# A change to a kernel

A Trainium2 kernel in Tile. Each change is traced through the code before it is run; then its result is given, and at the end why.

## The inputs

From the reference program:

~~~python
D_MODEL = 2048
BATCH = 1
SEQ = 256
DEPTH = 2
DEC_BATCH = 8
DEC_SEQ = 8
PAST_LEN = 1024
PAGE_SIZE = 128
N_META = 16
N_MIXERS = 2
N_HGRN_LAYERS = (DEPTH + 1) // 2
N_SWA_LAYERS = DEPTH // 2
HGRN_EXPAND = 128
HGRN_WIDTH = D_MODEL
HGRN_HEADS = HGRN_WIDTH // HGRN_EXPAND
HGRN_DK = HGRN_EXPAND
HGRN_DV = HGRN_WIDTH // HGRN_HEADS
HGRN_CHUNK = 64
SWA_HEAD_DIM = 64
SWA_Q_HEADS = D_MODEL // SWA_HEAD_DIM
SWA_KV_HEADS = SWA_Q_HEADS // 8
SWA_GROUP = SWA_Q_HEADS // SWA_KV_HEADS
SWA_WIDTH = SWA_Q_HEADS * SWA_HEAD_DIM
SWA_KV_WIDTH = SWA_KV_HEADS * SWA_HEAD_DIM
SWA_SCALE = SWA_HEAD_DIM ** -0.5
WINDOW = 128
SWA_BLOCK = 128
DEEPNORM_ALPHA = (2.0 * DEPTH) ** 0.25
DEEPNORM_BETA = (8.0 * DEPTH) ** -0.25
LN_EPS = 1e-5
RMS_EPS = 1e-6
kernel_name = 'hybrid_hgrn2_swa_sink_deepnorm_step'
_drawn_inputs = setup_inputs
def setup_inputs(seed: int = 0) -> dict:
    key = jax.random.key(seed)
    ks = jax.random.split(key, 16)
    nrm = jax.random.normal
    f32 = jnp.float32
    swa_in_width = 2 * SWA_WIDTH + 2 * SWA_KV_WIDTH
    return {
        'x_prompt': nrm(ks[0], (BATCH, SEQ, D_MODEL), f32),
        'x_sample': nrm(ks[1], (DEC_BATCH, DEC_SEQ, D_MODEL), f32),
        'state_hgrn': 0.5 * nrm(ks[2], (N_HGRN_LAYERS, DEC_BATCH, HGRN_HEADS, HGRN_DK, HGRN_DV), f32),
        'cache_swa_k': nrm(ks[3], (N_SWA_LAYERS, DEC_BATCH, WINDOW, SWA_KV_HEADS, SWA_HEAD_DIM), f32),
        'cache_swa_v': nrm(ks[4], (N_SWA_LAYERS, DEC_BATCH, WINDOW, SWA_KV_HEADS, SWA_HEAD_DIM), f32),
        'meta_tokens': nrm(ks[5], (N_META, D_MODEL), f32),
        'hgrn_w_in': nrm(ks[6], (N_HGRN_LAYERS, D_MODEL, 4 * HGRN_WIDTH), f32) * D_MODEL ** -0.5,
        'hgrn_lb_logits': 0.1 * nrm(ks[7], (DEPTH + 1, HGRN_WIDTH), f32),
        'hgrn_norm_w': 1.0 + 0.02 * nrm(ks[8], (N_HGRN_LAYERS, HGRN_HEADS, HGRN_DV), f32),
        'hgrn_w_out': nrm(ks[9], (N_HGRN_LAYERS, HGRN_WIDTH, D_MODEL), f32) * (HGRN_WIDTH ** -0.5 * DEEPNORM_BETA),
        'swa_w_in': nrm(ks[10], (N_SWA_LAYERS, D_MODEL, swa_in_width), f32) * D_MODEL ** -0.5,
        'swa_sinks': 0.5 * nrm(ks[11], (N_SWA_LAYERS, SWA_Q_HEADS), f32),
        'swa_w_out': nrm(ks[12], (N_SWA_LAYERS, SWA_WIDTH, D_MODEL), f32) * (SWA_WIDTH ** -0.5 * DEEPNORM_BETA),
        'ln_g': 1.0 + 0.02 * nrm(ks[13], (DEPTH, D_MODEL), f32),
        'ln_b': 0.02 * nrm(ks[14], (DEPTH, D_MODEL), f32),
    }
def setup_inputs(seed=0):
    import zlib
    import numpy as np
    out = dict(_drawn_inputs(seed))
    spreads = {}
    factors = {}
    for name, (base, spread) in spreads.items():
        noise = np.random.default_rng([zlib.crc32(name.encode()), seed]).standard_normal(out[name].shape)
        drawn = base * np.exp(spread * noise) if base else spread * noise
        out[name] = __import__('jax').numpy.asarray(drawn.astype(out[name].dtype))
    for name, factor in factors.items():
        out[name] = (out[name] * factor).astype(out[name].dtype)
    return out
~~~

## The kernel

This version passes the check below. Parts that the changes do not touch are left out, as marked.

~~~python
import math
from contextlib import ExitStack
import numpy as np
import concourse.bass as bass
import concourse.tile as tile
from concourse import mybir
from concourse.masks import make_identity
F32 = mybir.dt.float32
F32R = mybir.dt.float32r
U8 = mybir.dt.uint8
AF = mybir.ActivationFunctionType
ALU = mybir.AluOpType
AX = mybir.AxisListType
PSUM = bass.MemoryType.PSUM
P = 128
D = 2048
KT = D // P
# ... lines 18 to 22 left out
TY = T - TM
# ... lines 24 to 27 left out
KC = 4
NKC = KT // KC
BIG = 1e30
def level_masks():
# ... lines 32 to 66 left out
                            else:
                                ok = s // 8 == c // 8
                    m[p, 480 + blk * 128 + j * 32 + c] = ok
# ... lines 70 to 77 stand in the diff
    dist = (i + 16) - a
    f[:, 8:152] = np.where((dist >= 0) & (dist < 128), 0.0, -BIG)
    b = np.arange(256)[None, :]
# ... lines 81 to 85 left out
    for q in range(2):
        kb, kt = np.divmod(np.arange(64)[None, :], 8)
        f[:, 536 + 64 * q:600 + 64 * q] = np.where((kb == 4 * q + i // 32) & (kt <= t), 0.0, -BIG)
    return f
class Stream:
# ... lines 91 to 100 left out
    def add(self, tiles, kouter=False, last_first=True):
# ... lines 102 to 110 left out
    def spawn(self, g):
        self.side.append([self.tick, g])
    def raw(self, n, eng=None):
        e = self.e
        while self.nr < min(n, len(self.cseq)):
            t, kc = self.cseq[self.nr]
            rk = t.get("rk", 2)
            if kc % rk == 0:
                r = t.get("pool", e.wraw).tile([P, rk * KC, P], F32, tag="raw", name=f"raw_{t['name']}_{kc}")
                src = t["w"][kc * KC * P:(kc + rk) * KC * P, t["col"]:t["col"] + P].rearrange("(k p) c -> p k c", p=P)
# ... lines 121 to 124 left out
    def conv_hi(self, n):
        e = self.e
        while self.nh < min(n, len(self.cseq)):
            t, kc = self.cseq[self.nh]
            self.raw(self.nh + 1)
            hi = e.wcv.tile([P, KC, P], F32R, tag="whi", name=f"whi_{t['name']}_{kc}")
# ... lines 131 to 133 left out
    def conv(self, n):
        e = self.e
        while self.nc < min(n, len(self.cseq)):
            t, kc = self.cseq[self.nc]
            self.conv_hi(self.nc + 1)
            lo = e.wcv.tile([P, KC, P], F32R, tag="wlo", name=f"wlo_{t['name']}_{kc}")
            hi = t.pop(("hi", kc))
            e.nc.vector.tensor_tensor(lo, t.pop(("raw", kc)), hi.bitcast(F32), op=ALU.subtract)
# ... lines 142 to 157 left out
    def run(self):
        e = self.e
        nc = e.nc
        while self.i < len(self.seq):
# ... lines 162 to 166 left out
            if "ps" not in t:
                bank, tag = t.get("bank", (e.pj, "pj"))
# ... lines 169 to 174 left out
            hi, lo = t.pop(("hl", kc))
            for kk in range(KC):
# ... lines 177 to 180 left out
                first, last = t["done"] == 1, t["done"] == KT
# ... lines 182 to 192 left out
def hybrid_trunk(tc, x_prompt, x_sample, state_hgrn, cache_k, cache_v, meta, w_in0, lb_logits, norm_w, w_out0,
# ... lines 194 to 200 left out
    with es:
        es.enter_context(tc.manual_schedule())
        pool = lambda name, bufs=1, **kw: es.enter_context(tc.tile_pool(name=name, bufs=bufs, **kw))
        cp = pool("const")
# ... lines 205 to 213 stand in the diff
            return mm.tile([P, 512], F32, tag="mm", name=name)
        xh = [xp.tile([P, TX], F32R, tag=f"xh{k}", name=f"xh{k}") for k in range(KT)]
# ... lines 216 to 222 stand in the diff
        nc.vector.memset(mhalf, -0.5)
        st = Stream(e)
        def split(hi, lo, src):
            nc.scalar.copy(hi, src)
            nc.vector.tensor_tensor(lo, src, hi.bitcast(F32), op=ALU.subtract)
# ... lines 228 to 234 left out
        hp1 = hes.enter_context(tc.tile_pool(name="hg1", bufs=1))
        hp = hes.enter_context(tc.tile_pool(name="hg2", bufs=2))
# ... lines 237 to 239 left out
        def tile_of(name, col, w, hi, lo, epi, t0=0, n=T):
            return {"name": name, "col": col, "w": w, "xh": hi, "xl": lo, "epi": epi, "t0": t0, "n": n}
        xc = {}
        def load_x(c0, n):
            t = xin.tile([P, 3, n * P], F32, tag=f"xin{c0}", name=f"xin{c0}")
            cs = slice(c0 * P, (c0 + n) * P)
# ... lines 246 to 250 left out
        def trans_x(k):
            t = xc[k]
            ps = pm(f"xT{k}")
            nc.tensor.transpose(ps[:, 80:208], t[:, 0, :], ident)
            nc.tensor.transpose(ps[:, 208:336], t[:, 1, :], ident)
            nc.tensor.transpose(ps[:, 0:80], t[0:80, 2, :], ident[0:80, 0:80])
            nc.scalar.copy(xh[k][:, 0:NP], ps[:, NS:T])
            nc.scalar.copy(xh[k][:, NP:T], ps[:, 0:NS])
            nc.vector.tensor_tensor(xl[k][:, 0:NP], ps[:, NS:T], xh[k][:, 0:NP].bitcast(F32), op=ALU.subtract)
            nc.vector.tensor_tensor(xl[k][:, NP:T], ps[:, 0:NS], xh[k][:, NP:T].bitcast(F32), op=ALU.subtract)
# ... lines 261 to 267 stand in the diff
            nc.tensor.matmul(pw[:, 0:128], ones, ones, start=True, stop=True)
        ready = {}
        hd = {}
        one = {}
        for nm, w in (("f", 384), ("qp", 448), ("iT", 384), ("at", 3 * 132), ("a32", 96), ("sq0", 256),
                      ("sq1", 256), ("qi0", 177), ("qi1", 177), ("w64", 64)):
            one[nm] = hp1.tile([P, w], F32, tag=nm, name=nm)
            nc.gpsimd.memset(one[nm], 1.0 if nm == "w64" else 0.0)
        kx, qx = [], []
        for q in range(1, 4):
# ... lines 278 to 299 stand in the diff
        e3 = ct("e3", [P, 48])
        mx = ct("mx", [P, H])
        nw = tv[:, 48:64]
        lng = [tv[:, 64:80], tv[:, 80:96]]
        lnb = [tv[:, 96:112], tv[:, 112:128]]
        def prologue():
            trans_x(3)
            yield 8
            for k in range(KC, KT):
                trans_x(k)
                yield 2 if k < 2 * KC - 1 else 4
                if k == 5:
# ... lines 312 to 316 left out
                    nc.gpsimd.dma_start(mkf[:, 0:864], masks)
                    nc.gpsimd.dma_start(cst, consts)
                if k == 12:
                    ps = pm("tv_ps")
                    nc.tensor.transpose(ps[:, :P], vecs, ident)
                    nc.vector.tensor_copy(tv, ps[:, :P])
                    nc.vector.tensor_tensor(mx, tv[:, 0:16], tv[:, 16:32], op=ALU.max)
                    nc.vector.tensor_tensor(mx, mx, tv[:, 32:48], op=ALU.max)
# ... lines 325 to 333 stand in the diff
                    nc.vector.tensor_tensor(mx, e3[:, 0:16], e3[:, 16:32], op=ALU.add)
                    nc.vector.tensor_tensor(mx, mx, e3[:, 32:48], op=ALU.add)
                    nc.vector.reciprocal(mx, mx)
                    nc.vector.tensor_tensor(lb, e3[:, 0:16], mx, op=ALU.mult)
                    nc.vector.tensor_scalar(oml, lb, -1.0, 1.0, op0=ALU.mult, op1=ALU.add)
            e.DC = 7
            while st.nc < 12:
                yield 0
            nc.vector.tensor_copy(mk, mkf[:, 0:864])
            xes.close()
            open_oh()
        def padded(dst, src, func):
            func(dst[:, 0:288], src[:, 0:288])
            func(dst[:, 288:384].rearrange("p (j w) -> p j w", w=32)[:, :, 0:16],
                 src[:, 288:336].rearrange("p (j w) -> p j w", w=16))
# ... lines 349 to 352 left out
        def epi_f(h):
            def epi(ps):
# ... lines 355 to 357 left out
                kr = hp.tile([P, 384], F32, tag="kr", name=f"kr{h}")
                d["kr"] = kr
                def chain():
                    yield 2
                    nc.vector.tensor_scalar(f, f, oml[:, h:h + 1], lb[:, h:h + 1], op0=ALU.mult, op1=ALU.add)
                    nc.vector.tensor_scalar(kr, f, -1.0, 1.0, op0=ALU.mult, op1=ALU.add)
                st.spawn(chain())
            return epi
        def epi_q(h):
            def epi(ps):
                d = head_state(h)
                padded(d["qp"], ps, lambda o, i: nc.scalar.copy(o, i))
                st.spawn(head_chain(h))
            return epi
        def epi_i(h):
# ... lines 373 to 388 stand in the diff
                d = head_state(h)
                sg = hp.tile([P, T], F32, tag="sg", name=f"sg{h}")
# ... lines 391 to 395 left out
                def chain():
                    yield 2
                    nc.vector.tensor_tensor(sg, sg, ps, op=ALU.mult)
                    ready["g", h] = True
                st.spawn(chain())
# ... lines 401 to 424 left out
        tails = {}
# ... lines 426 to 428 left out
        def head_chain(h):
            d = head_state(h)
            kr, qp, a32, sq, qi = d["kr"], d["qp"], d["a32"], d["sq"], d["qi"]
            at = d["at"].rearrange("p (b w) -> p b w", b=3)
            kk = [kr] + kx
            qq = [qp] + qx
            def level(pl, o, li, wide=True):
                k, q = kk[min(li, 3)], qq[min(li, 3)]
                for blk in range(3):
                    for j in range(4 if blk < 2 or wide else 1):
                        c = blk * 128 + j * 32
                        nc.tensor.matmul(pl[32 * j:32 * j + 32, o + blk * 32:o + blk * 32 + 32], k[:, c:c + 32],
                                         q[:, c:c + 32], start=True, stop=True, tile_position=(0, 32 * j),
                                         skip_group_check=True)
# ... lines 443 to 456 left out
            k8, q8 = kk[3], qq[3]
            fs = hp.tile([P, 8], F32, tag="fs", name=f"fs{h}")
            t8 = tot[8]
            nc.gpsimd.tensor_copy(fs[:, 0:2], t8[:, 34:36])
            nc.gpsimd.tensor_copy(fs[:, 2:8].rearrange("p (j s) -> p j s", s=2),
                                  t8[:, 36:48].rearrange("p (j s) -> p j s", s=4)[:, :, 0:2])
            w64 = d["w64"]
            nc.gpsimd.tensor_copy(w64.rearrange("p (b t) -> p b t", t=8)[:, :, 7], fs)
# ... lines 465 to 467 left out
            for s in range(2):
                nc.gpsimd.tensor_tensor(sq[:, 64:256].rearrange("p (j w) -> p j w", w=64)[:, :, 40 * s:40 * s + 8],
# ... lines 470 to 479 stand in the diff
            adv(h - 1)
            adv(h - 2)
            yield 1
            update(k8, q8, 8, t8, 272)
# ... lines 484 to 486 left out
            for li in range(4):
                pick(pa, 96 * li, li)
            adv(h - 1)
            yield 2
            t16 = tot[16][:, 16:17]
            update(k8, q8, 16, tot[16], 256, kk[1], qq[1])
            tot[32] = total(h, 16, tot[16], 256)
            nc.vector.tensor_scalar(qq[1][:, 271:272], q8[:, 271:272], t16, None, op0=ALU.mult)
# ... lines 495 to 499 left out
            t128 = hp.tile([P, 2], F32, tag="t128", name=f"t128_{h}")
            nc.vector.tensor_tensor(t128[:, 0:1], t64[:, 2:3], t64[:, 3:4], op=ALU.mult)
# ... lines 502 to 504 left out
            nc.vector.tensor_tensor(halves(kr, 0, 64, 256), halves(k64, 0, 64, 256),
                                    t64.rearrange("p (b two) -> p b two", two=2)[:, :, 1:2].to_broadcast([P, 2, 64]),
                                    op=ALU.mult)
# ... lines 508 to 514 stand in the diff
            pb = lv.tile([P, 512], F32, tag="lv", name=f"lv{h}_b")
            d["pb"] = pb
            level(pb, 0, 4, wide=False)
            for blk in range(2):
                for a in range(2):
                    c = blk * 128 + 64 * a
                    nc.tensor.matmul(pb[64 * a:64 * a + 32, 96 + blk * 32:128 + blk * 32], kk[1][:, c:c + 32],
                                     qq[1][:, c + 31:c + 63], start=True, stop=True, tile_position=(0, 64 * a),
                                     skip_group_check=True)
                for a in range(2):
                    c = blk * 128
                    nc.tensor.matmul(pb[32 * a:32 * a + 32, 160 + 64 * blk:224 + 64 * blk],
                                     kk[2][:, c + 32 * a:c + 32 * a + 32], qq[2][:, c + 63:c + 127], start=True,
                                     stop=True, tile_position=(0, 32 * a), skip_group_check=True)
# ... lines 529 to 542 stand in the diff
                nc.scalar.copy(at[64 * a:64 * a + 32, 0:2, 64 * a + 32:64 * a + 64],
                               pb[64 * a:64 * a + 32, 96:160].rearrange("p (b w) -> p b w", b=2))
            nc.scalar.copy(at[0:64, 0:2, 64:128], pb[0:64, 160:288].rearrange("p (b w) -> p b w", b=2))
            for blk in range(3):
                o = 1 if blk < 2 else 0
                nc.vector.copy_predicated(
                    at[:, blk, o:o + 128].rearrange("p (j w) -> p j w", w=32),
                    mk[:, 480 + blk * 128:608 + blk * 128].rearrange("p (j w) -> p j w", w=32),
                    a32[:, blk * 32:blk * 32 + 32].unsqueeze(1).to_broadcast([P, 4, 32]))
            V = hp1.tile([P, 3, P], F32, tag="V", name=f"V{h}")
# ... lines 553 to 571 stand in the diff
                yield 2
                adv(h - 1)
                return
# ... lines 575 to 585 left out
            adv(h)
            yield 3
            adv(h)
# ... lines 589 to 619 stand in the diff
            for s in range(2):
                for j in range(4):
                    b = 2 * j + s
                    nc.tensor.matmul(po[32 * j:32 * j + 32, 256:384], sq[:, 32 * b:32 * b + 32], s0[:, b, :],
                                     start=s == 0, stop=False, tile_position=(0, 32 * j), skip_group_check=True)
            for j, c in ((0, 145), (1, 128)):
                nc.tensor.matmul(po[32 * j:32 * j + 32, 256:384], qi[:, c:c + 32], S[:, 1, :], start=False,
                                 stop=False, tile_position=(0, 32 * j), skip_group_check=True)
            for j in (2, 3, 0, 1):
                nc.tensor.matmul(po[32 * j:32 * j + 32, 256:384], at[:, 2, 32 * j:32 * j + 32], V[:, 2, :],
                                 start=False, stop=True, tile_position=(0, 32 * j), skip_group_check=True)
            nc.tensor.matmul(po[:, 128:256], at[:, 1, 0:128], V[:, 1, :], start=True, stop=False,
                             skip_group_check=True)
            nc.tensor.matmul(po[:, 128:256], qi[:, 0:128], S[:, 0, :], start=False, stop=True, skip_group_check=True)
            nc.tensor.matmul(po[:, 0:128], at[:, 0, 0:128], V[:, 0, :], start=True, stop=True, skip_group_check=True)
# ... lines 635 to 646 left out
            pt = hd[h + 1]["pb"] if h < H - 1 else pm(f"pt{h}")
            for j in range(3):
                nc.tensor.transpose(pt[:, j * P:(j + 1) * P], osc[:, j, :], ident)
            yield
            og = hp1.tile([P, T], F32, tag="og", name=f"og{h}")
# ... lines 652 to 659 left out
            split(oh[h], ol[h], og)
        tiles = {}
        for h in range(H):
# ... lines 663 to 668 stand in the diff
            t["pool"] = wst
        st.add(first, kouter=True)
        st.add([tiles[nm, h] for h in range(1, H) for nm in "fqig"])
        st.raw(1, nc.scalar)
# ... lines 673 to 675 left out
        st.raw(4)
        load_x(4, 4)
        st.raw(8)
        load_x(8, 4)
        st.raw(10)
        load_x(12, 4)
        st.conv(1)
# ... lines 683 to 694 left out
        def epi_z(j):
            def epi(ps):
                if "z2" not in zst:
                    st.drain()
                    hes.close()
                    zp = zes.enter_context(tc.tile_pool(name="z", bufs=1))
                    zst["z2"] = zes.enter_context(tc.tile_pool(name="z2", bufs=2))
# ... lines 702 to 705 left out
        def z_chain(j, ps):
# ... lines 707 to 711 left out
            nc.vector.scalar_tensor_tensor(z, xl[j][:, 0:T].bitcast(F32), ALPHA, z, op0=ALU.mult, op1=ALU.add)
# ... lines 713 to 719 left out
            else:
                dl = zst["z2"].tile([P, T], F32, tag="dl", name=f"dl{j}")
                nc.vector.tensor_tensor(dl, z, mean, op=ALU.subtract)
                nc.vector.scalar_tensor_tensor(mean, dl, 1.0 / (j + 1), mean, op0=ALU.mult, op1=ALU.add)
                nc.scalar.activation(dl, dl, AF.Square, scale=math.sqrt(j / (j + 1.0)))
            nc.vector.tensor_tensor(xl[j], zg, xh[j].bitcast(F32), op=ALU.subtract)
            if j > 0:
                yield 1
                (nc.gpsimd if j < KT - 1 else nc.vector).tensor_tensor(m2, m2, dl, op=ALU.add)
            if j == KT - 1:
                yield from ln_stats()
        zt = [tile_of(f"z{j}", j * P, w_out0[0], oh, ol, epi_z(j)) for j in range(KT)]
        st.add(zt[:3], kouter=True)
        st.add(zt[3:])
        def ln_stats():
            mean, m2 = zst["mean"], zst["m2"]
            yield 6
            ps = pm("ln_mean")
# ... lines 738 to 741 left out
            nc.vector.tensor_tensor(dev, mean, nmb, op=ALU.add)
            nc.scalar.activation(dev, dev, AF.Square, scale=4.0)
            nc.vector.tensor_tensor(m2, m2, dev, op=ALU.add)
            yield 4
            pv = pm("ln_var")
            blks = ((0, 128), (128, 128), (256, 80))
            for j, (o, n) in enumerate(blks):
                nc.tensor.matmul(pv[0:n, j:j + 1], m2[:, o:o + n], ones[:, 0:1], start=True, stop=True,
                                 skip_group_check=True)
            rs = ct("ln_rs", [P, 3])
# ... lines 752 to 757 left out
            for j, (o, n) in enumerate(blks):
                dgs.append(zst["z2"].tile([P, P], F32, tag=f"dg{j}", name=f"dg{j}", bufs=1))
# ... lines 760 to 762 left out
            for j, (o, n) in enumerate(blks):
                nc.tensor.matmul(pb[:, o:o + n], ones[0:n, :], dgs[j][0:n, 0:n], start=True, stop=True,
                                 skip_group_check=True)
            yield 1
            nc.scalar.copy(rbc, pb[:, :T])
        def unfold(dst, ps, n0, n, name, eng=None):
# ... lines 769 to 808 left out
        def epi_k(i):
            def epi(ps):
                if i == 0:
                    st.drain()
# ... lines 813 to 817 left out
                def chain():
                    yield from unfold(kT, ps, 0, T, f"k{i}")
                    nc.sync.dma_start(ksw[64:128, :], kT[0:64, :])
                    nc.sync.dma_start(ksw[0:64, :], kT[64:128, :])
                    yield 2
                    pt = pm(f"kt{i}")
                    nc.tensor.transpose(pt[:, 0:128], kT[:, 144:272], ident)
                    nc.tensor.transpose(pt[0:64, 128:256], kT[:, 272:336], ident)
                    def spread(src, u, half):
                        q, r = 2 * i + u, slice(64 * half, 64 * half + 64)
                        split(L["kzh", q][r, :], L["kzl", q][r, :], src[r, 0:NP])
                        nc.gpsimd.tensor_copy(L["knz", q][r, :], src[r, NP:T])
                    spread(kT, 0, 0)
                    spread(kT, 1, 1)
                    yield 1
                    cs = slice(128 * i, 128 * i + 128)
                    nc.scalar.copy(L["km2"][:, cs], pt[:, 0:128])
                    nc.scalar.copy(L["ks"][:, cs], pt[0:64, 128:256])
                    if i == 1:
                        out_cache(kp_out, ks_out, cache_k, L["km2"], L["ks"])
                    yield 8
                    spread(ksw, 0, 1)
                    spread(ksw, 1, 0)
# ... lines 841 to 848 left out
        def epi_v(i):
            def epi(ps):
                vT = L["ap"].tile([P, T], F32, tag="kT", name=f"vT{i}")
                def chain():
                    yield from unfold(vT, ps, 0, T, f"v{i}")
                    pt = pm(f"vt{i}")
                    nc.tensor.transpose(pt[:, 0:128], vT[:, 16:144], ident)
                    nc.tensor.transpose(pt[:, 128:256], vT[:, 144:272], ident)
                    nc.tensor.transpose(pt[0:16, 256:384], vT[:, 0:16], ident)
                    v2 = L["ap"].tile([P, P], F32, tag="v2", name=f"v2_{i}", bufs=1)
                    nc.vector.tensor_copy(v2.rearrange("p (u t) -> p u t", u=2),
                                          vT[:, 272:336].unsqueeze(1).to_broadcast([P, 2, 64]))
                    nc.tensor.transpose(pt[:, 384:512], v2, ident)
                    yield 1
                    cs = slice(128 * i, 128 * i + 128)
                    nc.scalar.copy(L["vm1"][:, cs], pt[:, 0:128])
                    nc.scalar.copy(L["vm2"][:, cs], pt[:, 128:256])
                    nc.scalar.copy(L["vm0"][0:16, cs], pt[0:16, 256:384])
                    for u in range(2):
                        nc.scalar.copy(L["vs"][64 * u:64 * u + 64, u, cs], pt[64 * u:64 * u + 64, 384:512])
                    if i == 1:
                        out_cache(vp_out, vs_out, cache_v, L["vm2"], L["vs"][:, 0])
                    yield 1
# ... lines 872 to 922 left out
        def visit(n, qq=None):
# ... lines 924 to 929 left out
            if n < KT:
                qh, ql = qq
                kh, kl = L["kzh", n // 4], L["kzl", n // 4]
                pa = [lv.tile([P, 512], F32, tag="lv", name=f"s{c}{n}") for c in "ab"]
                for o, w, t0, k0 in ((0, 144, 0, 0), (144, 256, 128, 16)):
                    for i, (a, b) in enumerate(((ql, kh), (qh, kl), (qh, kh))):
                        for h in range(2):
                            r = halves2[h]
                            nc.tensor.matmul(pa[h][:, o:o + w], a[r, t0:t0 + 128], b[r, k0:k0 + w], start=i == 0,
                                             stop=i == 2, tile_position=(64 * h, 0), skip_group_check=True)
            j = n - 1
            if 0 <= j < KT:
                sm = L["p", j]
                p1, p2 = pm(f"p1_{j}"), pm(f"p2_{j}")
                for h in range(2):
                    nc.tensor.transpose(p1[:, 256 * h:256 * h + 128], sm[:, h, 16:144], ident)
                    nc.tensor.transpose(p1[:, 256 * h + 128:256 * h + 256], sm[:, h, 144:272], ident)
                for h in range(2):
                    nc.tensor.transpose(p2[:, 128 * h:128 * h + 128], sm[:, h, 272:400], ident)
                    nc.tensor.transpose(p2[0:16, 256 + 128 * h:384 + 128 * h], sm[:, h, 0:16], ident)
            px = None
# ... lines 951 to 957 stand in the diff
                            nc.tensor.transpose(px[:, 128 * i:128 * i + 128], cd[:, i].rearrange("p h d -> p (h d)"),
                                                ident)
                    else:
                        for i in range(3):
                            nc.tensor.transpose(px[:, 128 * i:128 * i + 128],
                                                L["sp", q, u][:, 128 * i:128 * i + 128], ident)
            po = None
            j2 = n - 2
            if j2 >= 0:
                po = pm(f"ao{j2}")
            if 0 <= j2 < KT:
                vs = slice(64 * (j2 // 4), 64 * (j2 // 4) + 64)
                t1, t2 = L["t1", j2], L["t2", j2 % 2]
                for v, t, c0, o, w in (("vm1", t1, 0, 0, 256), ("vm2", t2, 0, 128, 128), ("vm0", t2, 256, 0, 128)):
                    for h in range(2):
                        nc.tensor.matmul(po[halves2[h], o:o + w], L[v][:, vs], t[:, c0 + w * h:c0 + w * h + w],
                                         start=v == "vm1", stop=v != "vm1", tile_position=(0, 64 * h),
                                         skip_group_check=True)
# ... lines 976 to 1038 left out
        def sample_scores(q, u):
            ap = L["ap"]
            knz, qs = L["knz", q], L["qs", q]
            ps = [lv.tile([P, 512], F32, tag="lv", name=f"ss{c}{q}_{u}") for c in "ab"]
            for own in range(2):
                for i in range(4):
                    for h in range(2):
                        r = halves2[h]
                        o, w = ((0, 64)[h], 128) if not own else ((128, 0)[h], 64)
                        nc.tensor.matmul(ps[h][32 * i:32 * i + 32, o:o + w], qs[r, 4 * u + i],
                                         knz[r, :] if own else L["kzs", u][r, i], start=True, stop=True,
                                         tile_position=(64 * h, 32 * i), skip_group_check=True)
# ... lines 1051 to 1063 left out
        def epi_gg(j):
            def epi(ps):
                g = L["gp"].tile([P, TY], F32, tag="g", name=f"g1_{j}")
                def chain():
                    yield from unfold(g, ps, TM, TY, f"g{j}", eng=nc.gpsimd)
                    while L["att"]:
                        yield 0
                    if "oh1" not in L:
                        aes.close()
                        op1 = les.enter_context(tc.tile_pool(name="ohl1", bufs=1))
                        L["gs"] = res.enter_context(tc.tile_pool(name="gs", bufs=2, side="right"))
                        L["oh1"] = [op1.tile([P, TY], F32R, tag=f"ph{k}", name=f"ph{k}") for k in range(KT)]
                        L["ol1"] = [op1.tile([P, TY], F32R, tag=f"pl{k}", name=f"pl{k}") for k in range(KT)]
                    sg = L["gs"].tile([P, TY], F32, tag="gsig", name=f"gsig{j}")
                    nc.scalar.activation(sg, g, AF.Sigmoid)
                    nc.vector.tensor_tensor(g, g, L["oT"][:, j, :], op=ALU.mult)
                    yield 2
                    nc.vector.tensor_tensor(g, g, sg, op=ALU.mult)
                    split(L["oh1"][j], L["ol1"][j], g)
                    for nm, k in (("xh", "oh1"), ("xl", "ol1")):
                        gated[nm] = L[k]
                    L["ngate"] += 1
# ... lines 1086 to 1090 left out
        Y = {}
# ... lines 1092 to 1109 left out
        def open_y():
            res.close()
            yp = yes.enter_context(tc.tile_pool(name="y", bufs=1))
            Y["p2"] = yes.enter_context(tc.tile_pool(name="y2", bufs=3))
# ... lines 1114 to 1122 left out
        def epi_y(j):
            def epi(ps):
                while "z" not in Y:
                    st.step()
                def chain():
                    yield 1 + 4 * j if j < 3 else 1
                    z = Y["p2"].tile([P, 3 * P], F32, tag="z1", name=f"z1_{j}")
                    r = Y["r", j]
                    nc.vector.scalar_tensor_tensor(z[:, 0:256], r[:, 0:256], ALPHA, ps[:, 0:256], op0=ALU.mult,
                                                   op1=ALU.add)
                    nc.vector.scalar_tensor_tensor(z[:, 256:384].rearrange("p (u t) -> p u t", u=2),
                                                   r[:, 256:320].unsqueeze(1).to_broadcast([P, 2, 64]), ALPHA,
                                                   ps[:, 256:320].unsqueeze(1).to_broadcast([P, 2, 64]),
                                                   op0=ALU.mult, op1=ALU.add)
                    Y["n"] += 1
                    yield 2
                    pt = pm(f"yt{j}")
                    for b in range(3):
                        nc.tensor.transpose(pt[:, 128 * b:128 * b + 128], z[:, 128 * b:128 * b + 128], ident)
                    yield 1
                    for b in range(3):
                        o = Y["bn"][:, b, j, :] if j < KT - 1 else Y["ag"][:, b, 3:9]
                        nc.vector.bn_stats(o, pt[:, 128 * b:128 * b + 128])
                    if j == KT - 2:
                        ag = Y["ag"]
                        nc.gpsimd.memset(ag[:, :, 0:1], 128.0 * (KT - 1))
                        for b in range(3):
                            nc.vector.bn_aggr(ag[:, b, 1:3], Y["bn"][:, b, 0:KT - 1].rearrange("p c s -> p (c s)"))
                        nc.vector.tensor_scalar(ag[:, :, 2:3], ag[:, :, 2:3], 128.0 * (KT - 1), LN_EPS * D,
                                                op0=ALU.mult, op1=ALU.add)
                    if j == KT - 1:
                        stats()
                    cs = slice(128 * j, 128 * j + 128)
                    nc.vector.tensor_tensor(Y["z"][:, :, cs], pt[:, 0:256].rearrange("p (b f) -> p b f", b=2),
                                            Y["g"][:, cs].unsqueeze(1).to_broadcast([P, 2, P]), op=ALU.mult)
                    h, c = divmod(j, 8)
                    hs = slice(64 * h, 64 * h + 64)
                    nc.vector.tensor_tensor(Y["zs"][hs, 128 * c:128 * c + 128], pt[hs, 256:384], Y["g"][hs, cs],
                                            op=ALU.mult)
                st.spawn(chain())
            return epi
        def gb_parts():
# ... lines 1165 to 1172 left out
            S, M = Y["S"], Y["M"]
# ... lines 1174 to 1182 left out
            for c in range(4):
                cs = slice(512 * c, 512 * c + 512)
                hi = Y["p2"].tile([96, 512], F32R, tag="gbh", name=f"gbh{c}", bufs=1)
# ... lines 1186 to 1190 left out
        def stats():
            M, S = Y["M"], Y["S"]
# ... lines 1193 to 1204 left out
            nc.vector.scalar_tensor_tensor(z0, Y["g"][:, 0:512], nm[:, 0:1], z0, op0=ALU.mult, op1=ALU.add)
            Sv = S.rearrange("p (b c) -> p b c", b=3)[:, :, 0:10].rearrange("p b (u c) -> p b u c", u=2)
            rb = rstd.unsqueeze(2).to_broadcast([P, 3, 2])
# ... lines 1208 to 1210 left out
            nc.vector.tensor_tensor(Sv[:, :, :, 1], nmx, Sv[:, :, :, 0].bitcast(F32), op=ALU.subtract)
            pS = pm("pS")
            nc.tensor.transpose(pS[0:96, 0:128], S.bitcast(F32), ident)
# ... lines 1214 to 1216 left out
            nc.vector.scalar_tensor_tensor(z0, z0, rstd[:, 0:1], Y["b"], op0=ALU.mult, op1=ALU.add)
            nc.sync.dma_start(y_prompt[0, 0:128, 0:512], z0)
        def final_norm():
            rstd, SL = Y["rstd"], Y["SL"]
# ... lines 1221 to 1227 stand in the diff
            R = []
            for i, (b, c) in enumerate(todo):
                R.append(pools[i][0].tile([P, 512], F32, tag=pools[i][1], name=f"R{i}"))
                n = 5 if b < 2 else 10
                nc.tensor.matmul(R[i], SL[32 * b:32 * b + n, :], Y["gb"][32 * b:32 * b + n, 512 * c:512 * c + 512],
                                 start=True, stop=True, tile_position=(32 * b, 0))
            late = []
            for i, (b, c) in enumerate(todo):
                zz = part(b, c)
                if b == 1 and c:
                    r = Y["g"][:, 512 * c:512 * c + 512]
                    nc.scalar.copy(r, R[i])
                    nc.gpsimd.tensor_tensor(zz, zz, r, op=ALU.add)
                    late.append((c, zz))
                    continue
                nc.vector.scalar_tensor_tensor(zz, zz, rstd[:, b:b + 1], R[i], op0=ALU.mult, op1=ALU.add)
# ... lines 1244 to 1256 left out
        st.add(kt[:1], last_first=False)
        st.add(kt[1:] + vt + qt + gt)
        yt = [tile_of(f"y{j}", j * P, w_out1[0], None, None, epi_y(j), 0, TY) for j in range(KT)]
        def before_y(kc):
            while not gated:
                st.step()
            if "n" not in Y:
                Y["n"] = 0
                Y["p1"] = yes.enter_context(tc.tile_pool(name="y1", bufs=4))
                st.spawn(residuals())
                st.spawn(opening())
# ... lines 1268 to 1273 stand in the diff
        st.drain()
        final_norm()
        yes.close()
# ... lines 1277 to 1286 left out
def kernel(**inputs):
# ... lines 1288 to 1293 left out
    for name, a in vals:
        arrays[f"in_{name}_dram"] = a
        args.append(nc.dram_tensor(f"in_{name}_dram", a.shape, mybir.dt.from_np(a.dtype), kind="ExternalInput").ap())
    for i, (shape, dtype) in enumerate(_OUTS):
        dt = mybir.dt.from_np(np.dtype(dtype))
        args.append(nc.dram_tensor(f"out_{i}_dram", shape, dt, kind="ExternalOutput").ap())
# ... lines 1300 to 1303 left out
~~~

## The check

Each version is built for the chip and then run in the instruction-level simulator with its race detector on. The run must end, and the outputs must be finite and agree with the reference within bounds. A version can fail by a data race, a semaphore race, a deadlock, NaN or inf, wrong values, a read of memory that it has not written, or a refusal by the build. The simulator fills memory that was never written with NaN and refuses most reads of bytes that still belong to an earlier tile. Tile gives a tile its slot at its first write; tiles of one tag take their slots in the order in which the code first writes them, while other ready work may be reordered; a deadlock over slots is found when the kernel is built. The race detector takes semaphore waits and drains, with what follows from them, as order. Queue order serves between TensorE's matmuls and transposes, except in the row-tile case below; on another engine it does not order a compute instruction's write after an earlier compute instruction's read, whatever the distance. It also counts as data races, when nothing orders them, two engines on one PSUM bank and 32-partition quadrant, reads included; two matmuls from different row tiles of one tiling mode into one bank and quadrant; and two Pool instructions in which different Q7 cores both read or both write the same 16 partitions, the cores being counted from each operand's start partition. A wait on an engine's compute instruction covers its earlier compute instructions. Most reads of SBUF or PSUM bytes last written under another tensor's name are refused, padding included.

## Change 1, to the kernel above

~~~diff
--- before.py
+++ after.py
@@ -70,8 +70,11 @@
     return m
 def constants():
     f = np.zeros((P, 664), np.float32)
-    for row in range(16, 112):
-        f[row, (row - 16) % 32 // 8] = 1.0
+    for row in range(P):
+        g, r = divmod(row, 32)
+        c = r // 8 - 1 if g == 0 else r // 8 + 1
+        if c < 3:
+            f[row, max(c, 0)] = 1.0
     f[[2, 4, 34, 36, 66, 68, 71, 73], 4] = -1.0
     i = np.arange(P)[:, None]
     a = np.arange(144)[None, :]
@@ -205,9 +208,9 @@
         xp = pool("xhl")
         e.wraw = pool("wraw", 4)
         e.wcv = pool("wcv", 10)
-        e.pj = pool("pj", 3, space=PSUM)
+        e.pj = pool("pj", 2, space=PSUM)
         lv = pool("lv", 2, space=PSUM)
-        mm = pool("mm", 3, space=PSUM)
+        mm = pool("mm", 4, space=PSUM)
         def ct(name, shape, dt=F32):
             return cp.tile(shape, dt, tag=name, name=name)
         def pm(name):
@@ -216,7 +219,6 @@
         xl = [xp.tile([P, TX], F32R, tag=f"xl{k}", name=f"xl{k}") for k in range(KT)]
         ident = ct("ident", [P, P])
         make_identity(nc, ident)
-        identr = ct("identr", [P, P], F32R)
         ones = ct("ones", [P, P])
         nc.vector.memset(ones, 1.0)
         mhalf = ct("mhalf", [P, 4])
@@ -261,7 +263,7 @@
         warm = ct("warm", [P, 1])
         vecs = ct("vecs", [P, P])
         mk = ct("mk", [P, 5 * 96 + 384], U8)
-        mkf = hp1.tile([P, 1024], F32, tag="vm", name="mkf")
+        mkf = hp1.tile([P, 864], F32, tag="mkf", name="mkf")
         cst = ct("cst", [P, 664])
         pw = pm("pw")
         for _ in range(8):
@@ -278,22 +280,6 @@
             for l, nm, w in ((kx, "kx", 384), (qx, "qx", 448)):
                 l.append(hp1.tile([P, w], F32, tag=f"{nm}{q}", name=f"{nm}{q}"))
                 nc.gpsimd.memset(l[-1], 0.0)
-        zero = one["at"]
-        K2 = hp1.tile([P, P], F32, tag="K2", name="K2")
-        nc.gpsimd.memset(K2, 0.0)
-        kS = hp1.tile([P, 2, 112], F32R, tag="kS", name="kS")
-        vS = hp1.tile([P, 2, 112], F32R, tag="vS", name="vS")
-        def hi_parts(dst, src, places):
-            for u, view in ((0, src[:, 272:304].rearrange("p (j c) -> p j c", j=2)),
-                            (1, src[:, 320:384].rearrange("p (j w) -> p j w", w=32)[:, :, 0:16])):
-                for o in places:
-                    nc.scalar.copy(dst[:, u, o:o + 32].rearrange("p (j c) -> p j c", j=2), view)
-        def lo_parts(dst, src, o):
-            for u, view in ((0, src[:, 272:304].rearrange("p (j c) -> p j c", j=2)),
-                            (1, src[:, 320:384].rearrange("p (j w) -> p j w", w=32)[:, :, 0:16])):
-                nc.vector.tensor_tensor(dst[:, u, o:o + 32].rearrange("p (j c) -> p j c", j=2), view,
-                                        dst[:, u, 16:48].bitcast(F32).rearrange("p (j c) -> p j c", j=2),
-                                        op=ALU.subtract)
         tv = ct("tv", [P, P])
         lb = ct("lb", [P, H])
         oml = ct("oml", [P, H])
@@ -325,9 +311,6 @@
                     for j in range(3):
                         nc.vector.tensor_tensor(e3[:, j * 16:j * 16 + 16], tv[:, j * 16:j * 16 + 16], mx,
                                                 op=ALU.subtract)
-                    nc.scalar.copy(identr, ident)
-                    for t in (kS, vS):
-                        nc.scalar.copy(t, zero[:, 0:224].rearrange("p (u c) -> p u c", u=2))
                 if k == 13:
                     nc.scalar.activation(e3, e3, AF.Exp)
                 if k == 14:
@@ -373,16 +356,7 @@
             def epi(ps):
                 d = head_state(h)
                 padded(d["iT"], ps, lambda o, i: nc.scalar.copy(o, i))
-                def chain():
-                    yield 2
-                    while h and ("v", h - 1) not in ready:
-                        yield 0
-                    hi_parts(vS, d["iT"], (16, 48))
-                    yield 2
-                    lo_parts(vS, d["iT"], 80)
-                    yield 2
-                    ready["i", h] = True
-                st.spawn(chain())
+                ready["i", h] = True
             return epi
         def epi_g(h):
             def epi(ps):
@@ -470,10 +444,7 @@
                                         q8[:, 288:384].rearrange("p (j w) -> p j w", w=32)[:, :, 8 * s:8 * s + 8],
                                         w64[:, 16:64].rearrange("p (j w) -> p j w", w=16)[:, :, 8 * s:8 * s + 8],
                                         op=ALU.mult)
-            hi_parts(kS, k8, (16, 80))
-            yield 2
-            lo_parts(kS, k8, 48)
-            yield 2
+            yield 3
             pa = lv.tile([P, 512], F32, tag="lv", name=f"lv{h}_a")
             for li in range(4):
                 level(pa, 96 * li, li)
@@ -508,7 +479,6 @@
             nc.scalar.copy(halves(kr, 0, 64, 256, True), halves(k64, 0, 64, 256, True))
             nc.vector.tensor_scalar(qi[:, 64:128], qq[2][:, 191:255], t64[:, 2:3], None, op0=ALU.mult)
             nc.scalar.copy(qi[:, 0:64], qq[2][:, 127:191])
-            nc.scalar.copy(kS[:, 0, 0:16].bitcast(F32), k8[:, 256:272])
             yield 5
             while ("i", h) not in ready:
                 yield 0
@@ -529,14 +499,11 @@
             adv(h - 1)
             iT = d["iT"]
             pk = pm(f"pk{h}")
-            for j in range(2):
-                nc.tensor.transpose(pk[:, j * P:(j + 1) * P], kr[:, j * P:(j + 1) * P], ident)
-                nc.tensor.transpose(pk[0:112, (j + 2) * P:(j + 3) * P], kS[:, j, :].bitcast(F32), ident)
+            for j in range(3):
+                nc.tensor.transpose(pk[:, j * P:(j + 1) * P], (kr if j < 2 else k8)[:, j * P:(j + 1) * P], ident)
             pv = pm(f"pv{h}")
             for j in range(3):
                 nc.tensor.transpose(pv[:, j * P:(j + 1) * P], iT[:, j * P:(j + 1) * P], ident)
-            for u, dst in ((0, pv[0:112, 384:512]), (1, pa[0:112, 384:512])):
-                nc.tensor.transpose(dst.bitcast(F32R), vS[:, u, :], identr)
             yield 1
             pick(pb, 0, 4, wide=False)
             for a in range(2):
@@ -553,19 +520,16 @@
             K = hp1.tile([P, 2, P], F32, tag="K", name=f"K{h}")
             nc.scalar.copy(V.rearrange("p j v -> p (j v)"), pv[:, 0:384])
             nc.scalar.copy(K.rearrange("p j v -> p (j v)"), pk[:, 0:256])
-            nc.scalar.copy(K2[0:16, :], pk[0:16, 256:384])
-            Vs = hp1.tile([112, 2, P], F32, tag="Vs", name=f"Vs{h}")
-            Ks = hp1.tile([112, 2, P], F32R, tag="Ks", name=f"Ks{h}")
-            nc.scalar.copy(Vs[:, 0, :], pv[0:112, 384:512])
-            nc.scalar.copy(Vs[:, 1, :], pa[0:112, 384:512])
-            nc.scalar.copy(Ks.rearrange("p j v -> p (j v)"), pk[0:112, 256:512])
-            vm = hp1.tile([P, 8, P], F32R, tag="vm", name=f"vm{h}")
-            for u in range(2):
-                nc.gpsimd.tensor_tensor(vm[0:112, 4 * u:4 * u + 4, :],
-                                        Vs[:, u, :].unsqueeze(1).to_broadcast([112, 4, P]),
-                                        cst[0:112, 0:4].unsqueeze(2).to_broadcast([112, 4, P]), op=ALU.mult)
+            Kp = [hp1.tile([P, P], F32R, tag=f"K{c}", name=f"K{c}{h}") for c in "hl"]
+            Vp = [hp1.tile([P, P], F32R, tag=f"V{c}", name=f"V{c}{h}") for c in "hl"]
+            vm = [hp1.tile([P, 3, P], F32R, tag=f"vm{c}", name=f"vm{c}{h}") for c in "hl"]
+            for (hi, lo), src in ((Kp, pk), (Vp, pv)):
+                split(hi, lo, src[:, 256:384])
+            for m, v in zip(vm, Vp):
+                nc.gpsimd.tensor_tensor(m, v.bitcast(F32).unsqueeze(1).to_broadcast([P, 3, P]),
+                                        cst[:, 0:3].unsqueeze(2).to_broadcast([P, 3, P]), op=ALU.mult)
             ready["v", h] = True
-            tails[h] = head_tail(h, at, V, K, Ks, vm, fs, t16, t128)
+            tails[h] = head_tail(h, at, V, K, Kp, vm, fs, t16, t128)
             if h < H - 1:
                 yield 2
                 adv(h - 1)
@@ -589,31 +553,34 @@
             for w in (4, 3, 2, 1):
                 yield w
                 adv(h)
-        def head_tail(h, at, V, K, Ks, vm, fs, t16, t128):
+        def head_tail(h, at, V, K, Kp, vm, fs, t16, t128):
             d = head_state(h)
             s0, sq, qi = d["s0"], d["sq"], d["qi"]
             psp = pm(f"psp{h}")
-            for j, (a, v) in enumerate(((K[:, 0, :], V[:, 0, :]), (K[:, 1, :], V[:, 1, :]), (K2, V[:, 2, :]))):
-                nc.tensor.matmul(psp[:, j * P:(j + 1) * P], a, v, start=True, stop=True, skip_group_check=True)
-            pss = []
-            for u in range(2):
-                pss.append(pm(f"pss{h}_{u}"))
-                nc.tensor.matmul(pss[u], Ks[:, u, :], vm[0:112, 4 * u:4 * u + 4, :].rearrange("p b v -> p (b v)"),
-                                 start=True, stop=True)
+            for j in range(2):
+                nc.tensor.matmul(psp[:, j * P:(j + 1) * P], K[:, j, :], V[:, j, :], start=True, stop=True,
+                                 skip_group_check=True)
+            pss = [pm(f"pss{h}_{j}")[:, 0:384 if j == 0 else 256] for j in range(3)] + [psp[:, 256:512]]
+            for i, (a, b) in enumerate(((1, 0), (0, 1), (0, 0))):
+                for j in range(4):
+                    r = slice(32 * j, 32 * j + 32)
+                    nc.tensor.matmul(pss[j], Kp[a][r, :],
+                                     vm[b][r, 0 if j == 0 else 1:3, :].rearrange("p b v -> p (b v)"), start=i == 0,
+                                     stop=i == 2, tile_position=(32 * j, 0), skip_group_check=True)
             yield
             S = hp1.tile([P, 2, P], F32, tag="S", name=f"S{h}")
             nc.scalar.copy(S[:, 0, :], psp[:, 0:P])
             nc.vector.scalar_tensor_tensor(S[:, 1, :], S[:, 0, :], t128[:, 0:1], psp[:, P:2 * P], op0=ALU.mult,
                                            op1=ALU.add)
             sp = hp1.tile([P, P], F32, tag="sp", name=f"sp{h}")
-            nc.vector.scalar_tensor_tensor(sp, S[:, 1, :], t16, psp[:, 2 * P:3 * P], op0=ALU.mult, op1=ALU.add)
+            nc.vector.scalar_tensor_tensor(sp, S[:, 1, :], t16, pss[0][:, 0:P], op0=ALU.mult, op1=ALU.add)
             nc.sync.dma_start(st_p[0, 0, h], sp)
             ns = hp1.tile([P, 8, P], F32, tag="ns", name=f"ns{h}")
             nc.gpsimd.tensor_tensor(ns, s0, fs.unsqueeze(2).to_broadcast([P, 8, P]), op=ALU.mult)
             yield
-            for u in range(2):
-                nu = ns[:, 4 * u:4 * u + 4, :].rearrange("p b v -> p (b v)")
-                nc.vector.tensor_tensor(nu, nu, pss[u], op=ALU.add)
+            for j in range(4):
+                nu = ns[:, 2 * j:2 * j + 2, :].rearrange("p b v -> p (b v)")
+                nc.vector.tensor_tensor(nu, nu, pss[j][:, 128 if j == 0 else 0:], op=ALU.add)
             nc.sync.dma_start(st_s[0, :, h].rearrange("b k v -> k b v"), ns)
             yield
             po = pm(f"po{h}")
@@ -663,6 +630,7 @@
             for nm, off, epi in (("f", 1, epi_f), ("q", 0, epi_q), ("i", 2, epi_i), ("g", 3, epi_g)):
                 tiles[nm, h] = tile_of(f"{nm}{h}", off * D + h * P, w_in0[0], xh, xl, epi(h))
         first = [tiles[nm, 0] for nm in "fqig"]
+        first[2]["bank"] = mm, "mm"
         first[3]["bank"] = lv, "lv"
         for t in first:
             t["rk"] = 1
@@ -951,7 +919,7 @@
             for kind in ("keys", "trans"):
                 if kind in todo:
                     q, u = todo[kind]
-                    px = e.pj.tile([P, 512], F32, tag="pj", name=f"{'ck' if kind == 'keys' else 'st'}{q}_{u}")
+                    px = pm(f"{'ck' if kind == 'keys' else 'st'}{q}_{u}")
                     if kind == "keys":
                         cd = L["cd", u]
                         for i in range(4):
@@ -1221,7 +1189,7 @@
             ys = y_sample.rearrange("b s d -> (b s) d")
             todo = [(0, 1), (1, 1), (2, 0), (0, 2), (1, 2), (2, 1), (0, 3), (1, 3), (1, 0)]
             pools = [(e.pj, "pj"), (e.pj, "pj"), (lv, "lv"), (lv, "lv"), (mm, "mm"), (mm, "mm"), (mm, "mm"),
-                     (e.pj, "pj"), (e.pj, "pj")]
+                     (mm, "mm"), (e.pj, "pj")]
             part = lambda b, c: Y["z"][:, b, 512 * c:512 * c + 512] if b < 2 else Y["zs"][:, 512 * c:512 * c + 512]
             for c in range(1, 4):
                 nc.scalar.activation(part(1, c), part(1, c), AF.Copy, scale=rstd[:, 1:2])
@@ -1268,6 +1236,7 @@
             for t in yt:
                 t["xh"], t["xl"] = gated["xh"], gated["xl"]
         yt[0]["before"] = before_y
+        yt[2]["bank"] = mm, "mm"
         st.add(yt[:3], kouter=True)
         st.add(yt[3:])
         st.run()
~~~

### Trace

Step 1. Inventory, in the diff's order.
- `constants`: columns 0:3 of `f` become a mask per 32-row group.
- PSUM pools: `pj` 3→2, `mm` 3→4, `lv` stays 2.
- `identr` goes.
- `mkf` gets its own tag, [P, 864].
- `K2`, `kS`, `vS`, `hi_parts`, `lo_parts` and `zero` go, with the prologue fills of `identr`, `kS` and `vS`.
- `epi_i`: the chain goes; `ready["i", h]` is set at once.
- `head_chain`: the two part copies and their yields become `yield 3`; the `kS` column copy goes.
- `pk` takes `k8` as third block; the `vS` transposes go.
- `Kp`, `Vp`, `vm` are new (tags Kh, Kl, Vh, Vl, vmh, vml).
- `head_tail`: 12 row-tiled matmuls into `pss[0..3]`; `sp` and `ns` read them.
- `first[2]` moves to `mm`; `px` becomes a `pm` tile; one `pools` entry of `final_norm` moves to `mm`; `yt[2]` moves to `mm`.

Step 2. Mask against layout. `padded` puts source 0:288 unchanged, then three runs of 16 at 288, 320 and 352. Block 2 therefore has prompt rows 0:16, sequence 0 at 16:24, sequence 1 at 24:32, sequence 2 at 32:40, sequence 3 at 40:48, and so on to sequence 7 at 104:112. The mask: row 0 gives c=-1, stored in column 0; row 8 gives c=0; row 16 gives 1; row 24 gives 2. Row 32 gives g=1, r=0, c=1; row 40 gives 2; row 48 gives 3, no entry. Row 104 gives 2. So group j holds sequences 2j and 2j+1 in columns 1 and 2, and group 0 holds the prompt tail in column 0. The indices agree.

Step 3. Do the shapes agree? `pss[0]` is 384 wide from `vm[b][0:32, 0:3]`; `pss[1]`, `pss[2]` and `psp[:, 256:512]` are 256 wide from `1:3`. The `ns` add for j=0 takes `pss[0][:, 128:]`, 256 wide, onto sequences 0 and 1; j=3 takes 256 onto 6 and 7. `sp` takes `pss[0][:, 0:P]`, the prompt tail. These match.

Step 4. Can padding rows bring NaN? `iT` was memset to 0.0, and `padded` writes only valid columns. `kx` was memset too, and `kr` is computed over all 384 columns from a memset `f`. What the hidden `update` writes in padding is not printed, but its sources are finite, and `vm` is zero there. No NaN enters on the printed lines.

Step 5. Is `k8` still head h's when `pk` reads it? `level(pb, 0, 4, wide=False)` reads `kk[3]`, the same tile, just before, and no yield stands between those matmuls and the transposes. The later printed updates carry limit 272 or 256, so columns 272:384 look intact and 256:272 hold their final content. The removed late copy of 256:272 also read that final content. `iT` was already overwritten immediately by `padded`, so dropping the `vS` chain moves no `iT` write.

Step 6. PSUM bits and row tiles. For each i, row tiles 0, 32, 64, 96 write four different banks. `pss[3]` shares its bank with the two prompt matmuls, which are 128-row matmuls, another tiling mode using all row groups. Each of those is one complete group. The first write at 256:512 has `start=True`; the PSUM page of the Trainium skill says this clears bits over the whole bank, not data. Columns 0:256 receive no later accumulation, so they survive. Steps i=1, 2 accumulate where i=0 set the bits. Within one bank the three matmuls are from one row tile.

Step 7. Operands. `split` gives the VectorE subtraction one PSUM input and one SBUF input. The Pool multiply reads `v` and `cst`, both SBUF, and writes F32R. `Kp` is F32R from ACT and DVE. Term order is lo·hi, hi·lo, hi·hi, a complete split product.

Step 8. Space. Per partition the head pool loses 512+896+896+1024+1024+4096 = 8448 bytes and gains 3456+2048+3072 = 8576. Const loses 512. The net is 384 bytes smaller while both are open. PSUM is 2+2+4 = 8 banks, exactly the memory.

Step 9. `mm` occupancy in the tail: `psp` and three `pss` take all four slots, where before three tiles took all three. The adds release them before `po` is written. In the first pass `i0` holds one `mm` slot while `trans_x` uses the other three, as many as before. Slots come from the free ones, so the held bank does not block the rotation.

Step 10. Which groups need several accumulators at once under `pj` = 2? `run` takes `bank, tag = t.get("bank", (e.pj, "pj"))` once per tile, guarded by `if "ps" not in t`, and the tile counts to `t["done"] == KT`. A `kouter=True` group walks chunks of K over all its tiles.
- `first`: f, q in `pj`; i in `mm`; g in `lv`. Two `pj` slots suffice.
- `yt[:3]`: y0, y1 in `pj`; y2 in `mm`. Two suffice.
- `zt[:3]`: `zt = [tile_of(f"z{j}", ...)]`, followed directly by `st.add(zt[:3], kouter=True)`. `tile_of` returns no `bank` key, and no printed line gives `zt[2]` one. z0, z1, z2 all ask for `pj`, three accumulators for two slots.

Step 11. The z group by hand. Chunk 0: z0's first matmul takes slot 0, z1's takes slot 1 (once the last g and i projections are read). z2's first matmul then needs a `pj` slot. z0 has done 4 of its KT=16 k-steps, so its slot is released only after step 16 and the read in `z_chain`. Those remaining z0 matmuls stand after z2's first matmul on TensorE. MATMULs stay in program order, by the tensor engine page of the Trainium skill, and `tc.manual_schedule()` is entered. z2 waits for z0's release, and z0's release waits for matmuls behind z2. z1 is in the same position.

Step 12. Could something break the cycle? The body of `add` is left out, so the exact place of the last chunk is unseen. But `first` is a four-tile `kouter` group, and both it and `yt[:3]` had their third tile moved out of `pj` here, which fits tiles open together. A `last_first` ordering changes when the last chunk comes, not that z2 begins before z0 ends. `epi_z` closes only `hes`; it does not add a bank. With three `pj` slots the group just fitted.

Step 13. Remaining places. `px` becomes a fourth `mm` tile beside `p1`, `p2` and `ao`, equal to the four slots. `final_norm` asks for `pj` 3, `lv` 2, `mm` 4; i=8 reuses a `pj` slot whose reader, the add for i=0, is written after all nine matmuls. That reader depends only on R0, and no later matmul precedes it on VectorE, so it can release the slot.

Step 14. Weighing. Arithmetic, masks, bits and space close. The z group's third accumulator has no slot, on every schedule, and the slot cycle would be found while building, before any values exist. The forecast is a deadlock over `pj`, with hidden bank assignment for `zt[2]` as the only way out.

Verdict before the run: it deadlocks (chance of passing: 8 in 100).

### Result

The version deadlocked.

~~~text
DeadlockException: Deadlock detected!
Tile pj_z2_8609 (needed by I-8610, InstMatmult from kernel.py::185) is waiting for a slot of tag 'pj' of pool 'pj' (bufs=2); all of that tag's slots are held by pj_z0_8454, pj_z1_8549.
Tile raw_z4_0_8642 (needed by I-8643, InstDMACopy from kernel.py::124) is waiting for a slot of tag 'raw' of pool 'wraw' (bufs=4); all of that tag's slots are held by raw_z1_2_8212, raw_z2_2_8236, raw_z3_0_8430, raw_z3_2_8545.
If the tiles on a line above must be live at the same time, raise bufs= for their tag or give some of them another tag.
  line 1269, in kernel: with tile.TileContext(nc) as tc:
~~~

## Trying a fix

Steps 10 and 11 found it: pj_z2_8609 waits while pj_z0_8454 and pj_z1_8549 hold both pj slots. z2 needs another bank, here lv. raw_z4_0_8642 likely only queues behind.

~~~diff
--- before.py
+++ after.py
@@ -698,4 +698,5 @@
                 yield from ln_stats()
         zt = [tile_of(f"z{j}", j * P, w_out0[0], oh, ol, epi_z(j)) for j in range(KT)]
+        zt[2]["bank"] = lv, "lv"
         st.add(zt[:3], kouter=True)
         st.add(zt[3:])
~~~

z0 and z1 then fit pj, and z2 holds one lv slot. Head 15 can run pa and pb in turn through the other, since the picks of pa precede pb; its tail keeps four mm slots. The risk is timing: if z2 starts before pa of head 15, pb of head 14 must already be free. The left-out yields decide that, and a later fault may have been hidden. Chance of passing: 80 in 100.

The patched version passed the check.

The pass confirms that z2 fits `lv` and that no fault was hidden on this path; the patched version was not run on a chip. It cures the fault for the check and keeps the change whole, with `pj` at two slots. It gives up one of the two `lv` slots to z2 while z2 is open. The timing risk, a guess at left-out yields, did not come about. z2 in `mm` was not run.

## Why change 1 failed

A tile of a tag waits for a slot of that tag, and the message states this. `tc.manual_schedule()` keeps TensorE's matmuls in program order here, so matmuls behind a blocked one cannot free its slot. The z lines are the same in the older kernel; three `pj` slots protected them. That z0's and z1's remaining matmuls stand behind z2's first is very likely; the body of `add` is left out.

On a chip. The build stops while the instructions are being ordered, so no program exists and nothing reaches a chip.

The trace in hindsight. Steps 10 and 11 decided it. Their counts hold: three z accumulators, two `pj` slots, and 4 of 16 k-steps for z0 at chunk 0. So do 8448 bytes against 8576 with 512 from const, and the eight PSUM banks. Step 7 says too much with "complete": the three terms leave out lo·lo, and the check passed without it. Step 12 rested on the left-out body of `add`; the message settles that z0 and z1 are still held when z2 begins. The patched version keeps the new masks, the row-tiled `pss` matmuls, `first[2]` in `mm`, the `px` move and the `final_norm` bank list, so the closings of steps 2 to 9 and 13 agree with a simulator pass.

To carry over. When a PSUM pool loses a slot, list every group that keeps several accumulators open, here each `st.add(..., kouter=True)`, and count how many of its tiles still take that pool by default. A bank override added to some groups says nothing for the one left without it.
